# A change to a kernel

A Trainium2 kernel in Tile. Each change is traced through the code before it is run; then its result is given, and at the end why.

## The inputs

From the reference program:

~~~python
D_MODEL = 1024
BATCH = 1
SEQ = 512
DEPTH = 2
HEAD_DIM = 64
N_HEADS_MOBA = 4
N_HEADS_FOX = 4
N_HEADS_MLA = 4
N_HEADS_DIL = 4
W_MOBA = N_HEADS_MOBA * HEAD_DIM
W_FOX = N_HEADS_FOX * HEAD_DIM
W_DIL = N_HEADS_DIL * HEAD_DIM
MOBA_BLOCK = 256
MOBA_TOPK = 3
MOBA_Q_CHUNK = 64
Q_BLOCK = 128
MLA_Q_RANK = 192
MLA_KV_RANK = 128
MLA_NOPE_DIM = 64
MLA_ROPE_DIM = 32
MLA_V_DIM = 64
MLA_Q_UP = N_HEADS_MLA * (MLA_NOPE_DIM + MLA_ROPE_DIM)
MLA_KV_UP = N_HEADS_MLA * (MLA_NOPE_DIM + MLA_V_DIM)
W_MLA = N_HEADS_MLA * MLA_V_DIM
DILATED_CONFIGS = ((128, 1), (512, 4), (2048, 16))
ROPE_THETA = 10000.0
RMS_EPS = 1e-6
D_FF = -(-8 * D_MODEL // (3 * 256)) * 256
IN_SIZES = (3 * W_MOBA, 3 * W_FOX, N_HEADS_FOX, MLA_Q_RANK, MLA_KV_RANK, MLA_ROPE_DIM, 3 * W_DIL)
D_IN = 3 * W_MOBA + 3 * W_FOX + N_HEADS_FOX + MLA_Q_RANK + MLA_KV_RANK + MLA_ROPE_DIM + 3 * W_DIL
MIX_WIDTH = W_MOBA + W_FOX + W_MLA + W_DIL
kernel_name = "hybrid_parallel_heads_decoder"
def setup_inputs(seed: int = 0) -> dict:
    key = jax.random.key(seed)
    ks = jax.random.split(key, 16)
    f32 = jnp.float32
    def nrm(k, shape, fan_in):
        return jax.random.normal(k, shape, f32) * (fan_in ** -0.5)
    def gain(k, dim):
        return 1.0 + 0.02 * jax.random.normal(k, (DEPTH, dim), f32)
    x = jax.random.normal(ks[0], (BATCH, SEQ, D_MODEL), f32)
    positions = jnp.broadcast_to(jnp.arange(SEQ, dtype=jnp.int32)[None, :], (BATCH, SEQ))
    return {
        "x": x,
        "positions": positions,
        "w_in": nrm(ks[1], (DEPTH, D_MODEL, D_IN), D_MODEL),
        "b_forget": 0.1 * jax.random.normal(ks[2], (DEPTH, N_HEADS_FOX), f32),
        "g_mla_q": gain(ks[3], MLA_Q_RANK),
        "w_mla_q_up": nrm(ks[4], (DEPTH, MLA_Q_RANK, MLA_Q_UP), MLA_Q_RANK),
        "g_mla_kv": gain(ks[5], MLA_KV_RANK),
        "w_mla_kv_up": nrm(ks[6], (DEPTH, MLA_KV_RANK, MLA_KV_UP), MLA_KV_RANK),
        "w_out": nrm(ks[7], (DEPTH, MIX_WIDTH, D_MODEL), MIX_WIDTH),
        "g_pre_mix": gain(ks[8], D_MODEL),
        "g_post_mix": gain(ks[9], D_MODEL),
        "w_gate": nrm(ks[10], (DEPTH, D_MODEL, D_FF), D_MODEL),
        "w_up": nrm(ks[11], (DEPTH, D_MODEL, D_FF), D_MODEL),
        "w_down": nrm(ks[12], (DEPTH, D_FF, D_MODEL), D_FF),
        "g_pre_ffn": gain(ks[13], D_MODEL),
        "g_post_ffn": gain(ks[14], D_MODEL),
    }
def setup_inputs(seed=0):
    import zlib
    import numpy as np
    out = dict(_drawn_inputs(seed))
    spreads = {}
    factors = {'g_mla_q': 8.0, 'g_mla_kv': 7.451, 'g_post_ffn': 3.47, 'b_forget': 6.057}
    for name, (base, spread) in spreads.items():
        noise = np.random.default_rng([zlib.crc32(name.encode()), seed]).standard_normal(out[name].shape)
        drawn = base * np.exp(spread * noise) if base else spread * noise
        out[name] = __import__('jax').numpy.asarray(drawn.astype(out[name].dtype))
    for name, factor in factors.items():
        out[name] = (out[name] * factor).astype(out[name].dtype)
    return out
~~~

## The kernel

This version passes the check below.

~~~python
import math
import numpy as np
import concourse.bass as bass
import concourse.tile as tile
from concourse import mybir
from concourse._compat import with_exitstack
F32 = mybir.dt.float32
F32R = mybir.dt.float32r
I32 = mybir.dt.int32
AF = mybir.ActivationFunctionType
ALU = mybir.AluOpType
PSUM = bass.MemoryType.PSUM
P = 128
S = 512
NT = S // P
D = 1024
KD = D // P
FF = 2816
KF = FF // P
EPS = 1e-6
NEG = -1e30
C_MOBA, C_FOX, C_LAT, C_DIL = 0, 768, 1536, 1892
N_LAT = 356
NR, NTMP, NPART, WRAW, WSPL = 12, 5, 4, 5, 6
PRW = P * NT * (NT + 1) // 2
SHARE_MIX, SHARE_HEADS, SHARE_FFN = 4, 10, 2
L_CQ, L_CKV, L_KR = 4, 196, 324
K_ID, K_TRI, K_CAUSAL, K_DIL, K_SGN, K_FQ, K_FR = 0, 128, 256, 768, 1280, 1281, 1282
K_ALL = K_FR + 16
def _constants():
    c = np.zeros((P, K_ALL), np.float32)
    p = np.arange(P)
    c[:, K_ID:K_ID + P] = np.eye(P)
    c[:, K_TRI:K_TRI + P] = p[:, None] <= p[None, :]
    d = p[:, None] - np.arange(S)[None, :] + (S - P)
    c[:, K_CAUSAL:K_CAUSAL + S] = np.where(d >= 0, 0.0, NEG)
    m = (d <= 128).astype(int) + (d % 4 == 0) + (d % 16 == 0)
    c[:, K_DIL:K_DIL + S] = np.where((d >= 0) & (m > 0), np.log(np.maximum(m, 1)), NEG)
    c[:, K_SGN] = np.where(p % 64 < 32, -1.0, 1.0)
    c[:, K_FQ] = (10000.0 ** (-(p % 32) / 32.0)).astype(np.float32)
    c[:, K_FR:K_FR + 16] = (10000.0 ** (-np.arange(16) / 16.0)).astype(np.float32)
    return c
def _two_pi_parts():
    parts, rest = [], 2.0 * math.pi
    for _ in range(3):
        e = math.floor(math.log2(rest)) - 7
        v = math.floor(rest / 2.0 ** e) * 2.0 ** e
        parts.append(v)
        rest -= v
    parts.append(float(np.float32(rest)))
    return parts
def f32(ap):
    return ap.bitcast(F32)
@with_exitstack
def decoder(ctx, tc, x, positions, w_in, b_forget, g_mla_q, w_mla_q_up, g_mla_kv, w_mla_kv_up,
            w_out, g_pre_mix, g_post_mix, w_gate, w_up, w_down, g_pre_ffn, g_post_ffn, consts, out):
    nc = tc.nc
    depth = w_in.shape[0]
    keep = ctx.enter_context(tc.tile_pool(name="keep", bufs=1))
    wp = ctx.enter_context(tc.tile_pool(name="wp", bufs=1))
    small = ctx.enter_context(tc.tile_pool(name="small", bufs=8))
    ps_mm = ctx.enter_context(tc.tile_pool(name="ps_mm", bufs=3, space=PSUM))
    ps_s = ctx.enter_context(tc.tile_pool(name="ps_s", bufs=2, space=PSUM))
    ps_t = ctx.enter_context(tc.tile_pool(name="ps_t", bufs=2, space=PSUM))
    ps_o = ctx.enter_context(tc.tile_pool(name="ps_o", bufs=1, space=PSUM))
    def bank(pool, name):
        return pool.tile([P, 512], F32, name=name, tag=pool.name)
    scratch = ctx.enter_context(tc.tile_pool(name="scratch", bufs=1, space=bass.MemoryType.DRAM))
    x_mid = [scratch.tile([S, D], F32, name=f"x_mid{l}") for l in range(depth - 1)]
    def R(dt, name):
        return keep.tile([P, 512], dt, name=name, tag="ring", bufs=NR)
    def T(dt, name):
        return keep.tile([P, 512], dt, name=name, tag="temp", bufs=NTMP)
    def H(name):
        return keep.tile([P, 512], F32, name=name, tag="part", bufs=NPART)
    def slot(tag, dt, name):
        n = 6 if tag == "E" else 4
        return keep.tile([P, n, 512], dt, name=name, tag="slot" + tag)[:, 0:4, :]
    def load_x(l, t):
        xt = [R(F32, "xt") for _ in range(2)]
        src = x[0] if l == 0 else x_mid[l - 1]
        for c in range(2):
            nc.sync.dma_start(xt[c], src[t * P:(t + 1) * P, 512 * c:512 * c + 512])
        return xt
    cst = keep.tile([P, K_ALL], F32, name="cst")
    x0 = load_x(0, 0)
    nc.scalar.dma_start(cst[:, K_ID:K_TRI], consts[:, K_ID:K_TRI])
    ident = cst[:, K_ID:K_ID + P]
    tri = cst[:, K_TRI:K_TRI + P]
    ones = keep.tile([P, P], F32, name="ones")
    nc.vector.memset(ones, 1.0)
    warm = small.tile([P, 1], F32, name="warm", tag="warm", bufs=1)
    nc.scalar.activation(warm, ones[:, 0:1], AF.Square)
    mhalf = keep.tile([P, 2], F32, name="mhalf")
    nc.vector.memset(mhalf, -0.5)
    cosT = keep.tile([P, S], F32, name="cosT")
    sinT = keep.tile([P, S], F32, name="sinT")
    cosN = keep.tile([P, NT, 16], F32, name="cosN")
    sinN = keep.tile([P, NT, 16], F32, name="sinN")
    ptb = [keep.tile([P, 512], F32R, name=f"ptb{i}") for i in range(2)]
    for z in ptb:
        nc.vector.memset(f32(z[:, 0:P]), 0.0)
    def gain(src, l, queue=nc.scalar):
        g = [R(F32, "gain") for _ in range(2)]
        for c in range(2):
            queue.dma_start(g[c], src[l:l + 1, 512 * c:512 * c + 512].broadcast_to([P, 512]))
        return g
    chunk_no = [0]
    pool_share = [SHARE_MIX]
    def weights(src, shape, into=None):
        raw = wp.tile([P] + shape, F32, name="wraw", tag="wraw", bufs=WRAW)
        if into is None:
            hi = wp.tile([P] + shape, F32R, name="whi", tag="whi", bufs=WSPL)
            lo = wp.tile([P] + shape, F32R, name="wlo", tag="wlo", bufs=WSPL)
        else:
            hi, lo = into
        nc.sync.dma_start(raw, src)
        nc.scalar.copy(hi, raw)
        chunk_no[0] += 1
        if pool_share[0] and chunk_no[0] % pool_share[0] == 0:
            nc.gpsimd.tensor_tensor(lo, raw, f32(hi), op=ALU.subtract)
        else:
            nc.vector.tensor_tensor(lo, raw, f32(hi), op=ALU.subtract)
        return hi, lo
    def weights_twice(src, shape):
        raw = wp.tile([P] + shape, F32, name="wraw", tag="wraw", bufs=WRAW)
        hi = wp.tile([P] + shape, F32R, name="whi", tag="whi", bufs=WSPL)
        lo = wp.tile([P] + shape, F32R, name="wlo", tag="wlo", bufs=WSPL)
        for i in range(2):
            nc.sync.dma_start(raw[64 * i:64 * i + 64], src)
        nc.scalar.copy(hi, raw)
        nc.vector.tensor_tensor(lo[0:64], raw[0:64], f32(hi[0:64]), op=ALU.subtract)
        return hi, lo
    def w_cols(l, c0, n, k0, kn):
        return w_in[l, k0 * P:(k0 + kn) * P, c0:c0 + n].rearrange("(k p) c -> p k c", p=P)
    def weights_v(l, c0, i):
        return weights(w_cols(l, c0, 256, 2 * i, 2), [2, 256])
    last_mm = [None]
    def mm3(ps, a_hi, a_lo, b_hi, b_lo, start, stop):
        nc.tensor.matmul(ps, a_hi, b_hi, start=start, stop=False)
        nc.tensor.matmul(ps, a_hi, b_lo, start=False, stop=False)
        last_mm[0] = nc.tensor.matmul(ps, a_lo, b_hi, start=False, stop=stop)
    def pre_norm(t, xt, g, h):
        hn, r = norm_stats(xt)
        norm_scale(xt, g, hn, r)
        return norm_turn(t, norm_transpose(hn), h)
    def norm_stats(xt):
        ss = small.tile([P, 2], F32, name="ss", tag="ss")
        hn = [T(F32, "hn") for _ in range(2)]
        for j in range(2):
            square_mean(hn[j], xt[j], ss[:, j:j + 1])
        return hn, row_rstd(ss)
    def norm_scale(xt, g, hn, r):
        for j in range(2):
            nc.vector.scalar_tensor_tensor(hn[j], xt[j], r, g[j], op0=ALU.mult, op1=ALU.mult)
        return hn
    def norm_transpose(hn):
        pts = []
        for j in range(2):
            pt = bank(ps_t, "hnT")
            for k in range(4):
                nc.tensor.transpose(pt[:, k * P:(k + 1) * P], hn[j][:, k * P:(k + 1) * P], ident)
            pts.append(pt)
        return pts
    def norm_turn(t, pts, h):
        for j in range(2):
            v = pts[j].rearrange("p (k t) -> p k t", k=4)
            hi, lo = [h[i][j][:, :, t * P:(t + 1) * P] for i in range(2)]
            last = nc.scalar.copy(hi, v), nc.vector.tensor_tensor(lo, v, f32(hi), op=ALU.subtract)
        return last
    def square_mean(junk, src, ss):
        nc.scalar.activation(junk, src, AF.Square, scale=D ** -0.5, accum_out=ss)
    def row_rstd(ss):
        r = small.tile([P, 1], F32, name="rstd", tag="rstd")
        nc.gpsimd.tensor_scalar(r, ss[:, 0:1], ss[:, 1:2], EPS, op0=ALU.add, op1=ALU.add)
        nc.gpsimd.tensor_tensor(r, r, mhalf[:, 0:1], op=ALU.pow)
        return r
    def rope_tables():
        pos = T(F32, "pos")
        posn = small.tile([P, NT], F32, name="posn", tag="posn", bufs=1)
        posi = T(I32, "posi")
        posni = small.tile([P, NT], I32, name="posni", tag="posni", bufs=1)
        nc.scalar.dma_start(posi, positions[0:1, :].broadcast_to([P, S]))
        nc.scalar.dma_start(posni, positions.rearrange("o (t p) -> p (o t)", p=P))
        nc.vector.tensor_copy(pos, posi)
        nc.vector.tensor_copy(posn, posni)
        nc.vector.tensor_scalar(pos, pos, cst[:, K_FQ:K_FQ + 1], None, op0=ALU.mult)
        angn = small.tile([P, NT * 16], F32, name="angn", tag="angn", bufs=1)
        for t in range(NT):
            nc.vector.tensor_scalar(angn[:, 16 * t:16 * (t + 1)], cst[:, K_FR:K_FR + 16], posn[:, t:t + 1], None, op0=ALU.mult)
        kn = small.tile([P, NT * 16], F32, name="kn", tag="kn", bufs=1)
        magic = 1.5 * 2.0 ** 23
        pi = 3.1415925
        for ang, k, ct, st in ((angn, kn, cosN.rearrange("p t j -> p (t j)"), sinN.rearrange("p t j -> p (t j)")),
                               (pos, f32(posi), cosT, sinT)):
            nc.vector.tensor_scalar(k, ang, 1.0 / (2.0 * math.pi), magic, op0=ALU.mult, op1=ALU.add)
            nc.vector.tensor_scalar(k, k, magic, None, op0=ALU.subtract)
            for c in _two_pi_parts():
                nc.vector.scalar_tensor_tensor(ang, k, -c, ang, op0=ALU.mult, op1=ALU.add)
            nc.vector.tensor_scalar(ang, ang, pi, -pi, op0=ALU.min, op1=ALU.max)
            nc.vector.tensor_scalar(k, ang, -1.0, None, op0=ALU.mult)
            nc.vector.tensor_tensor(k, k, ang, op=ALU.max)
            nc.vector.tensor_scalar(k, k, -1.0, math.pi / 2.0, op0=ALU.mult, op1=ALU.add)
            nc.scalar.activation(ct, k, AF.Sin)
            nc.scalar.activation(st, ang, AF.Sin)
        nc.vector.tensor_scalar(sinT, sinT, cst[:, K_SGN:K_SGN + 1], None, op0=ALU.mult)
    def mixing(l, h_in, in_slots, out_slots, w_first):
        def hh(k, ts=slice(0, S)):
            return h_in[0][k // 4][:, k % 4, ts]
        def hl(k, ts=slice(0, S)):
            return h_in[1][k // 4][:, k % 4, ts]
        mix = {}
        def proj_v(c0, tag):
            w = []
            vt = new_v(tag)
            def fetch():
                w.extend(w_first if w_first and c0 == C_FOX + 512 else [weights_v(l, c0, i) for i in range(4)])
            def step(t):
                ps = bank(ps_mm, "ps_v")
                ts = slice(t * P, (t + 1) * P)
                for k in range(KD):
                    hi, lo = w[k // 2]
                    mm3(ps[:, 0:256], hh(k, ts), hl(k, ts), hi[:, k % 2, :], lo[:, k % 2, :], k == 0, k == KD - 1)
                    yield 0.33
                put_v(vt, t, ps[:, 0:256].rearrange("p (a b d) -> p a b d", a=2, b=2))
            return vt, [(None if t else fetch, lambda t=t: step(t), 2.6) for t in range(NT)]
        def new_v(tag):
            return slot(tag, F32R, "v").rearrange("p t (c d) -> p t c d", d=64)
        def put_v(vt, t, src):
            v = vt[:, t].rearrange("p (a c) d -> p a c d", a=2)
            hi, lo = v[:, :, 0:4:3, :], v[:, :, 1:3, :]
            nc.scalar.copy(hi, src)
            nc.vector.tensor_tensor(lo, src, f32(hi), op=ALU.subtract)
        def fetch_T(c0):
            return [weights(w_cols(l, c0, P, 4 * i, 4), [4, P]) for i in range(2)]
        def proj_T(w):
            ps = bank(ps_mm, "ps_qk")
            for i in range(2):
                hi, lo = w[i]
                for j in range(4):
                    k = 4 * i + j
                    mm3(ps, hi[:, j, :], lo[:, j, :], hh(k), hl(k), k == 0, k == KD - 1)
                    yield 0.65
            return ps
        def rope(ps, scale):
            a = T(F32, "rope_a")
            b = T(F32, "rope_b")
            nc.scalar.mul(a, ps, scale)
            for i in range(4):
                o = i ^ 1
                nc.sync.dma_start(b[32 * o:32 * o + 32, :], a[32 * i:32 * i + 32, :])
            nc.vector.tensor_tensor(a, a, cosT, op=ALU.mult)
            nc.gpsimd.tensor_tensor(b, b, sinT, op=ALU.mult)
            nc.vector.tensor_tensor(a, a, b, op=ALU.add)
            return a
        def q_pair(src, scale):
            r = []
            for i in range(2):
                q = R(F32R, "q_stk")
                own, oth = slice(64 * i, 64 * i + 64), slice(64 - 64 * i, 128 - 64 * i)
                nc.scalar.mul(q[own], src[own], scale)
                nc.vector.scalar_tensor_tensor(q[oth], src[own], scale, f32(q[own]), op0=ALU.mult, op1=ALU.subtract)
                r.append(q)
            return r
        def k_pair(src):
            r = []
            kl = R(F32R, "kl_stk")
            for i in range(2):
                kh = R(F32R, "kh_stk")
                own, oth = slice(64 * i, 64 * i + 64), slice(64 - 64 * i, 128 - 64 * i)
                nc.scalar.copy(kh[own], src[own])
                nc.scalar.copy(kh[oth], src[own])
                nc.vector.tensor_tensor(kl[own], src[own], f32(kh[own]), op=ALU.subtract)
                r.append((kh, kl[own]))
            return r
        def proj_qk(c0, rotary):
            passes = {}
            q = {}
            w = {}
            def fetch(j):
                w[j] = fetch_T(c0 + P * (2 * (j % 2) + j // 2))
            def step_q(i):
                ps = yield from proj_T(w[2 * i])
                q[i] = q_pair(rope(ps, 0.125), 1.0) if rotary else q_pair(ps, 0.125)
            def step_k(i):
                ps = yield from proj_T(w[2 * i + 1])
                for j, (kh, kl) in enumerate(k_pair(rope(ps, 1.0) if rotary else ps)):
                    passes[2 * i + j] = [(q[i][j], kh), (q[i][j][64 * j:64 * j + 64], kl)]
            return passes, [(lambda j=j: fetch(j), lambda j=j: (step_k if j % 2 else step_q)(j // 2), 5.2) for j in range(4)]
        units_done = [0]
        half_mix = {}
        def attention(e0, tag, passes, vt, bias, spans, outer):
            units = [(h, sp) for sp in spans for h in range(4)] if outer else [(h, sp) for h in range(4) for sp in spans]
            return [(attend(e0, tag, h, sp[0], sp[1], passes, vt, bias), sum(sp) * (sp[1] - sp[0]) + sp[1], lambda h=h: h in passes)
                    for h, sp in units]
        def run(steps):
            for fetch, go, _ in steps:
                if fetch:
                    fetch()
                for _ in go():
                    pass
        def weave(parts):
            steps = [st for _, fill in parts for st in fill]
            def stream():
                for fetch, go, _ in steps:
                    if fetch:
                        fetch()
                    yield from go()
            work = stream()
            owed = [0.0]
            def spend(cost):
                owed[0] += cost
                while owed[0] > 0:
                    got = next(work, None)
                    if got is None:
                        owed[0] = 0.0
                        return
                    owed[0] -= got
            plan = []
            for units, fill in parts:
                rate = sum(f[2] for f in fill) / sum(u[1] for u in units)
                plan += [(gen, rate * weight, ready) for gen, weight, ready in units]
            def begin(i):
                while not plan[i][2]():
                    owed[0] -= next(work)
                next(plan[i][0])
            begin(0)
            for i, (gen, cost, _) in enumerate(plan):
                if i + 1 < len(plan):
                    begin(i + 1)
                for _ in gen:
                    spend(cost / 2)
            spend(1e9)
        def attend(e0, tag, h, qa, qb, passes, vt, bias):
            neg = small.tile([P, NT], F32, name="neg", tag="neg", bufs=3)
            e = e0 + h // 2
            nq = qb - qa
            den = small.tile([P, nq], F32, name="den", tag="den", bufs=4)
            pr = keep.tile([P, PRW], F32, name="pr", tag="pr", bufs=2)
            offs = {}
            off = 0
            for qt in range(qa, qb):
                nk = (qt + 1) * P
                ps = bank(ps_s, "ps_s")
                w = max(256, nk)
                n = len(passes[h])
                for i, (a, b) in enumerate(passes[h]):
                    nc.tensor.matmul(ps[:, 0:w], a[:, qt * P:(qt + 1) * P], b[:, 0:w], start=i == 0, stop=i == n - 1)
                p = pr[:, off:off + nk]
                nc.vector.tensor_tensor_reduce(p, ps[:, 0:nk], bias(h, qt, p), scale=-1.0, scalar=3e38,
                                               op0=ALU.add, op1=ALU.min, accum_out=neg[:, qt:qt + 1])
                nc.scalar.activation(p, p, AF.Exp, bias=neg[:, qt:qt + 1], scale=-1.0, accum_out=den[:, qt - qa:qt - qa + 1])
                offs[qt] = off
                off += nk
            nc.vector.reciprocal(den, den)
            for qt in range(qa, qb):
                p = pr[:, offs[qt]:offs[qt] + (qt + 1) * P]
                nc.gpsimd.tensor_scalar(p, p, den[:, qt - qa:qt - qa + 1], 1.0, op0=ALU.mult, op1=ALU.mult)
            yield
            ncol = (qb - qa) * P
            po = bank(ps_o, "ps_o")
            ops = {}
            def turn(blocks, hi, lo):
                pt = bank(ps_t, "pT")
                for i, (kt, qt) in enumerate(blocks):
                    nc.tensor.transpose(pt[:, i * P:(i + 1) * P], pr[:, offs[qt] + kt * P:offs[qt] + (kt + 1) * P], ident)
                n = len(blocks) * P
                nc.scalar.copy(hi, pt[:, 0:n])
                nc.vector.tensor_tensor(lo, pt[:, 0:n], f32(hi), op=ALU.subtract)
            def weigh(kt):
                mh, ml, o = ops[kt]
                v = vt[:, kt, 2 * h:2 * h + 2, :].rearrange("p a d -> p (a d)")
                nc.tensor.matmul(o, v, mh, start=kt == 0, stop=False)
                nc.tensor.matmul(o, v, ml, start=False, stop=kt == qb - 1)
            def turn_last():
                hi, lo = ptb
                turn([(qb - 1, qb - 1), (qb - 2, qb - 2), (qb - 2, qb - 1)], hi[:, P:512], lo[:, P:512])
                o = po[:, ncol - 256:ncol]
                ops[qb - 1] = (hi[:, 0:256], lo[:, 0:256], o)
                ops[qb - 2] = (hi[:, 256:512], lo[:, 256:512], o)
            units_done[0] += 1
            bufs = [[pta[:, 2 * j + i, :] for i in range(2)] for j in range(2)]
            if nq == 4:
                for kt in (0, 1):
                    n = (4 - kt) * P
                    hi, lo = [z[:, 0:n] for z in bufs[kt]]
                    turn([(kt, qt) for qt in range(kt, 4)], hi, lo)
                    ops[kt] = (hi, lo, po[:, kt * P:512])
            elif qa > 0:
                hi, lo = bufs[units_done[0] % 2]
                turn([(kt, qt) for kt in (0, 1) for qt in (qa, qa + 1)], hi, lo)
                for kt in (0, 1):
                    ops[kt] = (hi[:, 256 * kt:256 * kt + 256], lo[:, 256 * kt:256 * kt + 256], po[:, 0:ncol])
            if nq == 2:
                turn_last()
            yield
            if nq == 4:
                turn_last()
            if qb > 2:
                weigh(0)
                weigh(1)
                yield
            for kt in range(qb - 2, qb):
                weigh(kt)
            cols = slice(qa * P, qb * P)
            own, oth = slice(64 * (h % 2), 64 * (h % 2) + 64), slice(64 - 64 * (h % 2), 128 - 64 * (h % 2))
            if h % 2 == 0:
                half_mix[e, qa] = (H("mixf"), H("mixt"))
            mf, mt = half_mix[e, qa]
            nc.scalar.copy(mt[own, 0:ncol], po[oth, 0:ncol])
            nc.vector.tensor_tensor(mf[own, 0:ncol], po[own, 0:ncol], mt[own, 0:ncol], op=ALU.add)
            if h % 2 == 1:
                if e0 not in mix:
                    m = slot(tag, F32R, "mix")
                    for i in range(2):
                        mix[e0 + i] = (m[:, 2 * i, :], m[:, 2 * i + 1, :])
                mh, ml = mix[e]
                nc.scalar.copy(mh[:, cols], mf[:, 0:ncol])
                nc.gpsimd.tensor_tensor(ml[:, cols], mf[:, 0:ncol], f32(mh[:, cols]), op=ALU.subtract)
        def window(col):
            return lambda h, qt, tmp: cst[:, col + (NT - 1 - qt) * P:col + S]
        vt_fox, steps = proj_v(C_FOX + 512, out_slots[0])
        latq = slot(out_slots[3], F32, "lat")
        lat = [latq[:, t, :] for t in range(NT)]
        steps[0][0]()
        lat_hi = keep.tile([P, KD, N_LAT], F32R, name="lat_hi", tag="slotE")
        lat_lo = [slot(s, F32R, "lat_lo") for s in out_slots[1:3]]
        wl = [weights(w_in[l, k * P:(k + 1) * P, C_LAT:C_LAT + N_LAT], [N_LAT],
                      into=(lat_hi[:, k, :], lat_lo[k // 4][:, k % 4, 0:N_LAT])) for k in range(KD)]
        for t in range(NT):
            for _ in steps[t][1]():
                pass
            ps = bank(ps_mm, "ps_lat")
            ts = slice(t * P, (t + 1) * P)
            for k in range(KD):
                mm3(ps[:, 0:N_LAT], hh(k, ts), hl(k, ts), *wl[k], k == 0, k == KD - 1)
            nc.scalar.copy(lat[t][:, 0:N_LAT], ps[:, 0:N_LAT])
        fox_passes, fox_qk = proj_qk(C_FOX, False)
        run(fox_qk[:1])
        if l == 0:
            with tc.issue_after(normed[0].ins):
                nc.scalar.dma_start(cst[:, K_TRI:], consts[:, K_TRI:])
        bf = small.tile([P, 4], F32, name="bf", tag="bf", bufs=1)
        nc.sync.dma_start(bf, b_forget[l:l + 1, :].broadcast_to([P, 4]))
        fg = small.tile([P, NT, 4], F32, name="fg", tag="fg", bufs=1)
        ab = small.tile([P, NT, 4], F32, name="ab", tag="fab", bufs=1)
        ex = small.tile([P, NT, 4], F32, name="ex", tag="fex", bufs=1)
        up = small.tile([P, NT, 4], F32, name="up", tag="fup", bufs=1)
        for t in range(NT):
            nc.vector.tensor_tensor(fg[:, t, :], lat[t][:, 0:4], bf, op=ALU.add)
        nc.vector.tensor_scalar(ab, fg, -1.0, None, op0=ALU.mult)
        nc.vector.tensor_tensor(ab, ab, fg, op=ALU.min)
        nc.scalar.activation(ex, ab, AF.Exp)
        nc.vector.tensor_scalar(up, ex, 1.0, None, op0=ALU.add)
        nc.vector.tensor_scalar(ab, up, -1.0, None, op0=ALU.add)
        nc.vector.tensor_tensor(ex, ex, ab, op=ALU.subtract)
        nc.scalar.activation(ab, up, AF.Ln)
        nc.vector.reciprocal(up, up)
        nc.vector.tensor_tensor(ex, ex, up, op=ALU.mult)
        nc.vector.tensor_tensor(ab, ab, ex, op=ALU.add)
        nc.vector.tensor_scalar(fg, fg, 0.0, None, op0=ALU.min)
        nc.vector.tensor_tensor(fg, fg, ab, op=ALU.subtract)
        ncb = {}
        def fox_bias(h, qt, tmp):
            if h not in ncb:
                ncb[h] = T(F32, "ncb")
                nc.sync.dma_start(ncb[h].rearrange("p (t q) -> p t q", q=P),
                                  ncd.rearrange("(t h) q -> h t q", h=4)[h:h + 1].broadcast_to([P, NT, P]))
            nk = (qt + 1) * P
            nc.vector.scalar_tensor_tensor(tmp, ncb[h][:, 0:nk], cum[:, qt, h:h + 1], window(K_CAUSAL)(h, qt, tmp),
                                           op0=ALU.add, op1=ALU.add)
            return tmp
        if l == 0:
            with tc.issue_after(normed[0].ins), tc.issue_after(normed[1].ins):
                rope_tables()
        gq = keep.tile([P, 192], F32, name="gq", tag="gq", bufs=1)
        gkv = keep.tile([P, P], F32, name="gkv", tag="gkv", bufs=1)
        nc.sync.dma_start(gq, g_mla_q[l:l + 1, :].broadcast_to([P, 192]))
        nc.sync.dma_start(gkv, g_mla_kv[l:l + 1, :].broadcast_to([P, P]))
        jk = T(F32, "jk")
        pq0, pq1 = bank(ps_t, "cq0T"), bank(ps_t, "cq1T")
        pkv = bank(ps_s, "ckvT")
        for t in range(NT):
            ss = small.tile([P, 2], F32, name="ss2", tag="ss2")
            zq, zkv = lat[t][:, L_CQ:L_CKV], lat[t][:, L_CKV:L_KR]
            nc.scalar.activation(jk[:, 0:192], zq, AF.Square, accum_out=ss[:, 0:1])
            nc.scalar.activation(jk[:, 192:320], zkv, AF.Square, accum_out=ss[:, 1:2])
            r = small.tile([P, 2], F32, name="r2", tag="r2")
            nc.gpsimd.tensor_scalar(r[:, 0:1], ss[:, 0:1], 1.0 / 192, EPS, op0=ALU.mult, op1=ALU.add)
            nc.gpsimd.tensor_scalar(r[:, 1:2], ss[:, 1:2], 1.0 / 128, EPS, op0=ALU.mult, op1=ALU.add)
            nc.gpsimd.tensor_tensor(r, r, mhalf, op=ALU.pow)
            nc.vector.scalar_tensor_tensor(zq, zq, r[:, 0:1], gq, op0=ALU.mult, op1=ALU.mult)
            nc.vector.scalar_tensor_tensor(zkv, zkv, r[:, 1:2], gkv, op0=ALU.mult, op1=ALU.mult)
            ts = slice(t * P, (t + 1) * P)
            nc.tensor.transpose(pq0[:, ts], lat[t][:, L_CQ:L_CQ + P], ident)
            nc.tensor.transpose(pq1[0:64, ts], lat[t][:, L_CQ + P:L_CKV], ident)
            nc.tensor.transpose(pkv[:, ts], zkv, ident)
        def split(src, rows=P):
            hi, lo = R(F32R, "sp_hi"), R(F32R, "sp_lo")
            nc.scalar.copy(hi[0:rows], src)
            nc.vector.tensor_tensor(lo[0:rows], src, f32(hi[0:rows]), op=ALU.subtract)
            return hi[0:rows], lo[0:rows]
        q0, kvT = split(pq0), split(pkv)
        q1 = R(F32R, "q1_stk")
        nc.scalar.copy(q1[0:64], pq1[0:64])
        nc.vector.tensor_tensor(q1[64:128], pq1[0:64], f32(q1[0:64]), op=ALU.subtract)
        run(fox_qk[1:2])
        wq0 = weights(w_mla_q_up[l, 0:P, :], [384])
        wq1 = weights_twice(w_mla_q_up[l, P:192, :], [384])
        wkv = weights(w_mla_kv_up[l], [512])
        nat = keep.tile([P, 8, 4, 96], F32, name="nat", tag="slotE")
        qn = [nat[:, t] for t in range(NT)]
        kn = [nat[:, NT + t] for t in range(NT)]
        vt_mla = new_v(out_slots[1])
        def rope_nat(x1, x2, c, s, o1, o2, t1):
            nc.vector.tensor_tensor(o1, x1, c, op=ALU.mult)
            nc.vector.tensor_tensor(t1, x2, s, op=ALU.mult)
            nc.vector.tensor_tensor(o1, o1, t1, op=ALU.subtract)
            nc.vector.tensor_tensor(o2, x2, c, op=ALU.mult)
            nc.vector.tensor_tensor(t1, x1, s, op=ALU.mult)
            nc.vector.tensor_tensor(o2, o2, t1, op=ALU.add)
        rk = small.tile([P, NT, 32], F32, name="rk", tag="rk", bufs=1)
        t4 = small.tile([P, NT, 16], F32, name="t4", tag="t4", bufs=1)
        kr = latq[:, :, L_KR:N_LAT]
        rope_nat(kr[:, :, 0:16], kr[:, :, 16:32], cosN, sinN, rk[:, :, 0:16], rk[:, :, 16:32], t4)
        for t in range(NT):
            ts = slice(t * P, (t + 1) * P)
            ps = bank(ps_mm, "ps_qup")
            mm3(ps[:, 0:384], q0[0][:, ts], q0[1][:, ts], wq0[0], wq0[1], True, False)
            nc.tensor.matmul(ps[:, 0:384], q1[:, ts], wq1[0], start=False, stop=False)
            nc.tensor.matmul(ps[:, 0:384], q1[0:64, ts], wq1[1][0:64], start=False, stop=True)
            qr = small.tile([P, 4, 32], F32, name="qr", tag="qr", bufs=2)
            t1 = small.tile([P, 4, 16], F32, name="t1", tag="t1", bufs=2)
            pv = ps[:, 0:384].rearrange("p (h d) -> p h d", h=4)
            nc.scalar.mul(qn[t][:, :, 0:64], pv[:, :, 0:64], 96.0 ** -0.5)
            nc.scalar.mul(qr, pv[:, :, 64:96], 96.0 ** -0.5)
            rope_nat(qr[:, :, 0:16], qr[:, :, 16:32], cosN[:, t, None, :].to_broadcast([P, 4, 16]),
                     sinN[:, t, None, :].to_broadcast([P, 4, 16]), qn[t][:, :, 64:80], qn[t][:, :, 80:96], t1)
            ps = bank(ps_mm, "ps_kvup")
            mm3(ps, kvT[0][:, ts], kvT[1][:, ts], wkv[0], wkv[1], True, True)
            kv = ps.rearrange("p (h c d) -> p h c d", h=4, c=2)
            nc.scalar.copy(kn[t][:, :, 0:64], kv[:, :, 0, :])
            put_v(vt_mla, t, ps.rearrange("p (a b c d) -> p a b c d", a=2, b=2, c=2)[:, :, :, 1, :])
            nc.vector.tensor_copy(kn[t][:, :, 64:96], rk[:, t, None, :].to_broadcast([P, 4, 32]))
        pta = slot(out_slots[3], F32R, "pta")
        mla_passes = {}
        def mla_head(h):
            qk = []
            for src in (qn, kn):
                pt = bank(ps_t, "natT")
                for t in range(NT):
                    nc.tensor.transpose(pt[0:96, t * P:(t + 1) * P], src[t][:, h, :], ident)
                qk.append(split(pt[0:96], 96))
            (qh, ql), (kh, kl) = qk
            mla_passes[h] = [(qh, kh), (ql, kh), (qh, kl)]
            yield 0.9
        heads = [(None, lambda h=h: mla_head(h), 0.9) for h in range(4)]
        vt_moba, v_moba = proj_v(C_MOBA + 512, out_slots[2])
        moba_passes, moba_qk = proj_qk(C_MOBA, True)
        dil_passes, dil_qk = proj_qk(C_DIL, True)
        psc = bank(ps_s, "ps_cum")
        fgs = fg.rearrange("p t h -> p (t h)")
        for u in range(NT):
            nc.tensor.matmul(psc[:, 4 * u:16], ones if u else tri, fgs[:, 0:16 - 4 * u], start=u == 0, stop=u == NT - 1)
        cum = small.tile([P, NT, 4], F32, name="cum", tag="cum", bufs=1)
        ncum = small.tile([P, NT, 4], F32, name="ncum", tag="ncum", bufs=1)
        pv = psc[:, 0:16].rearrange("p (t h) -> p t h", h=4)
        nc.vector.tensor_copy(cum, pv)
        nc.vector.tensor_scalar(ncum, pv, -1.0, None, op0=ALU.mult)
        ncd = scratch.tile([NT * 4, P], F32, name="ncd", tag="ncd", bufs=2)
        nc.sync.dma_start(ncd.rearrange("c p -> p c"), ncum.rearrange("p t h -> p (t h)"))
        run(heads[:1])
        vt_dil, v_dil = proj_v(C_DIL + 512, "E")
        causal = window(K_CAUSAL)
        early, late = [2, 3, 4, 5, 0, 1], [6, 7]
        wo = {}
        xt = []
        gains = []
        h2 = []
        park = {}
        def fetch_early(c):
            room = [None] * len(early)
            if c == 0:
                q = [slot(out_slots[i], F32R, "wearly") for i in (0, 1)]
                room = [(a[:, 2 * i, :], a[:, 2 * i + 1, :]) for a in q for i in range(2)] + [None] * 2
            for e, into in zip(early, room):
                wo[e, c] = weights(w_out[l, e * P:(e + 1) * P, 512 * c:512 * c + 512], [512], into=into)
        def fetch_late(c):
            q = slot(in_slots[1 + 2 * c], F32R, "wlate")
            for i, e in enumerate(late):
                wo[e, c] = weights(w_out[l, e * P:(e + 1) * P, 512 * c:512 * c + 512], [512],
                                   into=(q[:, 2 * i, :], q[:, 2 * i + 1, :]))
        def project(t, c, es):
            ts = slice(t * P, (t + 1) * P)
            ps = bank(ps_mm, "ps_out")
            for i, e in enumerate(es):
                mm3(ps, mix[e][0][:, ts], mix[e][1][:, ts], *wo[e, c], i == 0, i == len(es) - 1)
                yield 0.65
            return ps
        def parked(t, c):
            if c == 0:
                if not park:
                    park["q"] = slot(in_slots[2], F32, "park")
                park[t, c] = park["q"][:, t, :]
            else:
                park[t, c] = keep.tile([P, PRW], F32, name="park", tag="pr", bufs=2)[:, 0:512]
            return park[t, c]
        def step_first(t, c, es):
            ps = yield from project(t, c, es)
            nc.scalar.copy(parked(t, c), ps)
        def close(t, ys):
            ss = small.tile([P, 2], F32, name="ssp", tag="ssp")
            for c in range(2):
                jk = T(F32, "jk2")
                square_mean(jk, ys[c], ss[:, c:c + 1])
                nc.vector.tensor_tensor(park[t, c], ys[c], gains[0][c], op=ALU.mult)
            r = row_rstd(ss)
            for c in range(2):
                nc.vector.scalar_tensor_tensor(xt[t][c], park[t, c], r, xt[t][c], op0=ALU.mult, op1=ALU.add)
            hn, r = norm_stats(xt[t])
            norm_scale(xt[t], gains[1], hn, r)
            def turn(behind):
                with tc.issue_after(behind.ins):
                    norm_turn(t, norm_transpose(hn), h2)
            turns.append(turn)
        turns = []
        def prepare():
            gains.extend([gain(g_post_mix, l), gain(g_pre_ffn, l)])
            xt.extend(load_x(l, t) for t in range(NT))
            h2.extend(new_h(out_slots))
            fetch_early(1)
        def step_last(t):
            ps = yield from project(t, 1, early + late)
            parked(t, 1)
            close(t, [park[t, 0], ps])
        def step_close(t):
            for c in range(2):
                ps = yield from project(t, c, late)
                nc.vector.tensor_tensor(park[t, c], ps, park[t, c], op=ALU.add)
            close(t, [park[t, 0], park[t, 1]])
        def fetch_first():
            fetch_late(0)
            fetch_late(1)
        fox = attention(2, "M0", fox_passes, vt_fox, fox_bias, [(0, NT)], False)
        mla = attention(4, "M1", mla_passes, vt_mla, causal, [(0, NT)], False)
        moba = attention(0, "M2", moba_passes, vt_moba, causal, [(0, NT)], False)
        dil = attention(6, in_slots[0], dil_passes, vt_dil, window(K_DIL), [(0, 2), (2, 4)], True)
        pool_share[0] = SHARE_HEADS
        weave([(fox, fox_qk[2:] + v_moba + heads[1:]),
               (mla, moba_qk[:2] + v_dil),
               (moba, moba_qk[2:] + dil_qk[:1] + [(lambda: fetch_early(0), lambda: iter(()), 0)] + dil_qk[1:]),
               (dil[0:4], [(fetch_first, lambda: step_first(2, 0, early), 3.9), (None, lambda: step_first(3, 0, early), 3.9)]),
               (dil[4:8], [(None, lambda: step_first(0, 0, early + late), 5.2), (None, lambda: step_first(1, 0, early + late), 5.2),
                           (prepare, lambda: step_last(0), 5.2), (None, lambda: step_last(1), 5.2),
                           (None, lambda: step_first(2, 1, early), 5.1)])])
        run([(None, lambda: step_first(3, 1, early), 0)])
        turns[0](last_mm[0])
        run([(None, lambda: step_close(2), 0)])
        turns[1](last_mm[0])
        run([(None, lambda: step_close(3), 0)])
        return xt, h2, turns[2:]
    def ffn(l, xt, h, turns, f_slots, after):
        fq = []
        for tag in f_slots + ["M0", "M1"]:
            q = slot(tag, F32, "f")
            fq += [q[:, i, :] for i in range(4)]
        def w_of(src, j, into=(None, None)):
            cs = slice(j * P, (j + 1) * P)
            return [weights(src[l, 4 * i * P:4 * (i + 1) * P, cs].rearrange("(k p) c -> p k c", p=P), [4, P], into=into[i])
                    for i in range(2)]
        def block(ps, w, hs):
            for k in range(KD):
                hi, lo = w[k // 4]
                mm3(ps[:, hs], hi[:, k % 4, :], lo[:, k % 4, :], h[0][k // 4][:, k % 4, hs], h[1][k // 4][:, k % 4, hs],
                    k == 0, k == KD - 1)
        pool_share[0] = SHARE_FFN
        room = keep.tile([P, 6, 512], F32R, name="w_half", tag="slotE")
        room = [room[:, i, :].rearrange("p (k c) -> p k c", c=P) for i in range(4)]
        halves = [(bank(ps_mm, "ps_g"), w_of(w_gate, 0)), (bank(ps_mm, "ps_u"), w_of(w_up, 0)),
                  (bank(ps_mm, "ps_g"), w_of(w_gate, 1)), (bank(ps_o, "ps_u"), w_of(w_up, 1, (room[0:2], room[2:4])))]
        for hs in (slice(0, 256), slice(256, 512)):
            for i, (ps, w) in enumerate(halves):
                block(ps, w, hs)
                if i % 2 == 1 and turns:
                    turns.pop(0)(last_mm[0])
        pool_share[0] = 0
        for j in range(KF):
            if j < 2:
                (pg, _), (pu, _) = halves[2 * j:2 * j + 2]
            else:
                wg, pg = w_of(w_gate, j), bank(ps_mm, "ps_g")
                block(pg, wg, slice(0, 512))
                wu, pu = w_of(w_up, j), bank(ps_mm, "ps_u")
                block(pu, wu, slice(0, 512))
            f = fq[j]
            nc.scalar.activation(f, pg, AF.Silu)
            nc.vector.tensor_tensor(f, f, pu, op=ALU.mult)
        tail = 4
        gpost = gain(g_post_ffn, l)
        acc = [[bank(p, "ps_d") for p in ps] for ps in ((ps_t, ps_t), (ps_s, ps_s), (ps_mm, ps_mm), (ps_mm, ps_o))]
        def load(j, into=None, w_into=(None, None)):
            fh, fl = into or (T(F32R, "fh"), T(F32R, "fl"))
            nc.scalar.copy(fh, fq[j])
            nc.vector.tensor_tensor(fl, fq[j], f32(fh), op=ALU.subtract)
            return fh, fl, [weights(w_down[l, j * P:(j + 1) * P, 512 * c:512 * c + 512], [512], into=w_into[c]) for c in range(2)]
        def step(t, j, fh, fl, w, cs=(0, 1)):
            ts = slice(t * P, (t + 1) * P)
            for c in cs:
                mm3(acc[t][c], fh[:, ts], fl[:, ts], w[c][0], w[c][1], j == 0, j == KF - 1)
        for j in range(KF - tail):
            ops = load(j)
            for t in range(NT):
                step(t, j, *ops)
        room = [q[:, i, :] for tag in ("M2", f_slots[0], f_slots[3]) for q in [slot(tag, F32R, "tail")] for i in range(4)]
        ops = [load(KF - tail + i, room[2 * i:2 * i + 2], (room[8:10], room[10:12]) if i == tail - 1 else (None, None))
               for i in range(tail)]
        for t in range(NT):
            for c in range(2):
                for i in range(tail):
                    step(t, KF - tail + i, *ops[i], cs=(c,))
            y = [R(F32, "y") for _ in range(2)]
            ss = small.tile([P, 2], F32, name="ssp", tag="ssp")
            for c in range(2):
                jk = T(F32, "jk3")
                square_mean(jk, acc[t][c], ss[:, c:c + 1])
                nc.vector.tensor_tensor(y[c], acc[t][c], gpost[c], op=ALU.mult)
            r = row_rstd(ss)
            for c in range(2):
                nc.vector.scalar_tensor_tensor(xt[t][c], y[c], r, xt[t][c], op0=ALU.mult, op1=ALU.add)
            after(t)
    def new_h(slots):
        tiles = [slot(s, F32R, "h") for s in slots]
        return (tiles[0:2], tiles[2:4])
    set_a, set_b = ["0", "1", "2", "3"], ["4", "5", "6", "7"]
    g = gain(g_pre_mix, 0, nc.sync)
    h = new_h(set_a)
    xt = {0: x0}
    w_first = []
    with tc.manual_schedule(engines={mybir.EngineType.Activation, mybir.EngineType.DVE, mybir.EngineType.Pool}):
        st, tr = {}, {}
        for o in "s0 a0 w0 w1 t0 s1 w2 w3 a1 s2 t1 a2 s3 t2 a3 t3".split():
            t = int(o[1])
            if o[0] == "s":
                if t:
                    xt[t] = load_x(0, t)
                st[t] = norm_stats(xt[t])
            elif o[0] == "a":
                tr[t] = norm_transpose(norm_scale(xt[t], g, *st[t]))
            elif o[0] == "w":
                w_first.append(weights_v(0, C_FOX + 512, t))
            else:
                normed = norm_turn(t, tr[t], h)
    for l in range(depth):
        pool_share[0] = SHARE_MIX
        xt, h, turns = mixing(l, h, set_a, set_b, w_first if l == 0 else None)
        nxt = []
        def after(t):
            dst = out[0] if l + 1 == depth else x_mid[l]
            for c in range(2):
                nc.sync.dma_start(dst[t * P:(t + 1) * P, 512 * c:512 * c + 512], xt[t][c])
            if l + 1 < depth:
                if not nxt:
                    nxt.append(gain(g_pre_mix, l + 1))
                    nxt.append(new_h(set_b))
                pre_norm(t, xt[t], nxt[0], nxt[1])
        ffn(l, xt, h, turns, set_a, after)
        if nxt:
            h = nxt[1]
        set_a, set_b = set_b, set_a
_INS = ["x", "positions", "w_in", "b_forget", "g_mla_q", "w_mla_q_up", "g_mla_kv", "w_mla_kv_up", "w_out",
        "g_pre_mix", "g_post_mix", "w_gate", "w_up", "w_down", "g_pre_ffn", "g_post_ffn"]
def kernel(**inputs):
    import concourse.bacc as bacc
    from concourse.bass_utils import run_bass_kernel_spmd
    nc = bacc.Bacc("TRN2", target_bir_lowering=False, num_devices=1)
    arrays, args = {}, []
    named = [(n, np.ascontiguousarray(inputs[n])) for n in _INS] + [("consts", _constants())]
    for name, a in named:
        arrays[f"in_{name}_dram"] = a
        args.append(nc.dram_tensor(f"in_{name}_dram", a.shape, mybir.dt.from_np(a.dtype), kind="ExternalInput").ap())
    o = nc.dram_tensor("out_0_dram", (1, S, D), F32, kind="ExternalOutput").ap()
    with tile.TileContext(nc) as tc:
        decoder(tc, *args, o)
    r = run_bass_kernel_spmd(nc, [arrays], core_ids=[0])
    return r.results[0]["out_0_dram"]
~~~

## The check

Each version is built for the chip and then run in the instruction-level simulator with its race detector on. The run must end, and the outputs must be finite and agree with the reference within bounds. A version can fail by a data race, a semaphore race, a deadlock, NaN or inf, wrong values, a read of memory that it has not written, or a refusal by the build. The simulator fills memory that was never written with NaN and refuses most reads of bytes that still belong to an earlier tile. Tile gives a tile its slot at its first write; tiles of one tag take their slots in the order in which the code first writes them, while other ready work may be reordered; a deadlock over slots is found when the kernel is built.

## Change 1, to the kernel above

~~~diff
--- before.py
+++ after.py
@@ -21,7 +21,8 @@
 NEG = -1e30
 C_MOBA, C_FOX, C_LAT, C_DIL = 0, 768, 1536, 1892
 N_LAT = 356
-NR, NTMP, NPART, WRAW, WSPL = 12, 5, 4, 5, 6
+NR, NTMP, NPART, WRAW, WSPL = 12, 4, 2, 5, 6
+NKL = 2
 PRW = P * NT * (NT + 1) // 2
 SHARE_MIX, SHARE_HEADS, SHARE_FFN = 4, 10, 2
 L_CQ, L_CKV, L_KR = 4, 196, 324
@@ -100,6 +101,11 @@
     ptb = [keep.tile([P, 512], F32R, name=f"ptb{i}") for i in range(2)]
     for z in ptb:
         nc.vector.memset(f32(z[:, 0:P]), 0.0)
+    klz = [[keep.tile([P, 512], F32R, name=f"klz{i}{j}") for j in range(NKL)] for i in range(2)]
+    klz_turn = [0]
+    for i in range(2):
+        for z in klz[i]:
+            nc.gpsimd.memset(f32(z[64 - 64 * i:128 - 64 * i]), 0.0)
     def gain(src, l, queue=nc.scalar):
         g = [R(F32, "gain") for _ in range(2)]
         for c in range(2):
@@ -264,14 +270,16 @@
             return r
         def k_pair(src):
             r = []
-            kl = R(F32R, "kl_stk")
+            turn = klz_turn[0] % NKL
+            klz_turn[0] += 1
             for i in range(2):
                 kh = R(F32R, "kh_stk")
+                kl = klz[i][turn]
                 own, oth = slice(64 * i, 64 * i + 64), slice(64 - 64 * i, 128 - 64 * i)
                 nc.scalar.copy(kh[own], src[own])
                 nc.scalar.copy(kh[oth], src[own])
                 nc.vector.tensor_tensor(kl[own], src[own], f32(kh[own]), op=ALU.subtract)
-                r.append((kh, kl[own]))
+                r.append((kh, kl))
             return r
         def proj_qk(c0, rotary):
             passes = {}
@@ -285,7 +293,7 @@
             def step_k(i):
                 ps = yield from proj_T(w[2 * i + 1])
                 for j, (kh, kl) in enumerate(k_pair(rope(ps, 1.0) if rotary else ps)):
-                    passes[2 * i + j] = [(q[i][j], kh), (q[i][j][64 * j:64 * j + 64], kl)]
+                    passes[2 * i + j] = [(q[i][j], kh), (q[i][j], kl)]
             return passes, [(lambda j=j: fetch(j), lambda j=j: (step_k if j % 2 else step_q)(j // 2), 5.2) for j in range(4)]
         units_done = [0]
         half_mix = {}
@@ -473,8 +481,8 @@
         if l == 0:
             with tc.issue_after(normed[0].ins), tc.issue_after(normed[1].ins):
                 rope_tables()
-        gq = keep.tile([P, 192], F32, name="gq", tag="gq", bufs=1)
-        gkv = keep.tile([P, P], F32, name="gkv", tag="gkv", bufs=1)
+        gains_lat = R(F32, "gqkv")
+        gq, gkv = gains_lat[:, 0:192], gains_lat[:, 192:320]
         nc.sync.dma_start(gq, g_mla_q[l:l + 1, :].broadcast_to([P, 192]))
         nc.sync.dma_start(gkv, g_mla_kv[l:l + 1, :].broadcast_to([P, P]))
         jk = T(F32, "jk")
~~~

### Trace

1. The hunks, in order.
 - Constants: `NTMP` 5 to 4 (tag "temp"), `NPART` 4 to 2 (tag "part"), new `NKL = 2`.
 - Setup: four fixed F32R tiles `klz{i}{j}` of [128, 512], a counter `klz_turn`, and GpSimd memsets of half of each tile.
 - `k_pair`: `kl` comes from `klz[i][turn]` instead of the ring, and the whole tile is returned.
 - `step_k`: the second pass contracts over all 128 partitions.
 - Latent gains: `gq` and `gkv` become columns 0:192 and 192:320 of one ring tile.

2. Space. The change adds 4 x 2048 = 8192 bytes and drops 2048 (temp), 4096 (part), 768 (gq) and 512 (gkv), a net +768, so the total is added up, with sizes rounded to 32 bytes per partition.
 - `keep`: cst 5216, ones 512, mhalf 32, cosT and sinT 4096, cosN and sinN 512, ptb 4096, making 14464. Ring 24576, temp 8192, part 4096, slots 0 to 7 65536, M0 to M2 24576, E 12288, pr 10240, klz 8192. Sum 172160.
 - `wp`: 5 x 2048 + 12 x 2048 = 34816.
 - `small`: warm 32, ss 256, rstd 256, posn and posni 64, angn and kn 512, neg 96, den 128, bf 32, fg/fab/fex/fup 256, ss2 and r2 512, rk 512, t4 256, qr 1024, t1 512, cum and ncum 128, ssp 256. Sum 4832.
 - Total 211808. The Trainium skill's SBUF page gives 224 KiB less a 16 KiB descriptor scratch, 212992 bytes. It fits with about 1,200 to spare, a thin margin. Keeping separate gq and gkv would have given 213088, which is over.

3. Are the zero halves the right ones? For i=0, `z[64 - 64 * i:128 - 64 * i]` is 64:128, and `own` in `k_pair` is 0:64. For i=1 the memset covers 0:64 and `own` is 64:128. So every partition is written, once by the memset and then by `nc.vector.tensor_tensor(kl[own], ...)`, before the matmul reads the full tile. Columns run 0:512 in both. The memset writes through `f32(...)` into an F32R tile, which is also how `ptb` gets the zeros that a matmul reads. GpSimd writes SBUF here, not PSUM, so the engine is legal.

4. Values of the widened pass. `q[own]` holds the rounded query and `q[oth]` its residue. `(q[i][j], kl)` contracts own by kl, as before, plus residue by exact zero. The residue is finite, so the extra term is 0. Together with `(q, kh)`, where `kh` holds the key in both halves, the result equals the earlier sum.

5. Can a klz tile be overwritten before its last reader is emitted? Calls per layer: fox k0 turn 0, fox k1 turn 1, moba k0 turn 0, moba k1 turn 1, dil k0 turn 0, dil k1 turn 1. All QK matmuls of a unit come before the first `yield` of `attend`, that is, in `begin`.
 - moba k0 sits in the mla fill, after all four fox units have begun.
 - moba k1 is filler of the moba part or is pulled by `begin(moba2)`; fox heads 2 and 3 are long past.
 - dil k0 ends about 20.8 into a 31.2 moba fill, spread at 7.8 per unit, so within moba unit 2. Moba heads 0 and 1 have begun already.
 - dil k1 ends at about 31.2, and moba head 3 begins at 15.6.
 - Dil's second span reads both turns up to its last unit. The next rewrite is fox k0 of layer 1, after the whole weave.
 Six calls per layer leave the turn at 0 again. Every rewrite follows its readers in program order, so Tile's dependency tracking orders the write after the read.

6. `NPART = 2`: can two pairs of mix tiles be live? `half_mix[e, qa] = (H("mixf"), H("mixt"))` happens at even h, and the last use is at odd h. The part after the first `yield` of unit i runs out in `for _ in gen` before unit i+1 goes past its first part. For dil the order is heads 0 to 3 on (0,2), then heads 0 to 3 on (2,4), so the keys (6,0), (7,0), (6,2), (7,2) follow one another. A new pair waits for the GpSimd subtract of the previous one, which depends on nothing later. No cycle; less overlap.

7. `NTMP = 4`: the hard place is the deferred `turn`, which keeps `hn`. close(0): jk2 x2, then hn0 x2. close(1): jk2 x2 in the other two slots; these are junk, released after their write, and hn1 takes them. Four live. `step_first(3, 1, early)` takes no temp tile, and `turns[0]` then frees hn0. close(2) uses those two slots for jk2 and then hn2; `turns[1]` frees hn1; close(3) likewise. `turns[2:]` run in the FFN's first half-pass, before `load` asks for fh and fl. Would slots handed out strictly in rotation block? With five slots hn1's second tile would already land on hn0's first and wait for `turns[0]`, but Tile describes allocation from a free pool; four then suffice.

8. Other temp users. In the opening order s0 a0 ... s1, hn0 is done at a0 before s1 writes; later pairs follow suit. `rope_tables` holds pos and posi. Fox holds up to four `ncb`, each read only in a unit's first part, and the fox fill takes no temp tile. Rope holds a and b. The FFN holds fh and fl for two j. All stay within four.

9. The ring with `gqkv`. At that point fox q holds 2; gqkv makes 3; splits and q1_stk 5 more, 8; fox kh 2, 10 of 12. gqkv's last readers are the `zq` and `zkv` scalings of t=3, emitted before the splits. Its DMA waits at most for norm tiles whose work depends only on earlier DMAs. Later needs shrink: each k_pair takes 2 ring tiles, not 3, so `prepare` (4 gains + 8 xt = 12) has to wait for 8 dil tiles rather than 10. The mla heads 1 to 3 still need 12 after mla0 has begun, as emitted before; the fill costs have not changed.

10. The two gain DMAs write disjoint columns, and the reads take the matching ones: 192 for `zq`, 128 for `zkv`. `gains_lat` does not collide with the list `gains` by name.

11. Weighing. No fault found. The riskiest new access is the reuse of `klz[i][turn]` with only two turns, closed by `begin`, which emits all QK reads of a head before a k_pair two calls later. Next comes the space margin of about 1,200 bytes, which holds under the stated limit. The forecast is that the version builds and agrees with the reference.

Verdict before the run: it passes the check (chance of passing: 89 in 100).

### Result

The version passed the check. It also gave the right result on a Trainium2 chip.

## Why change 1 passed

A near version deadlocked:

~~~text
DeadlockException: Deadlock detected!
Tile y_5825 (needed by I-5830, InstTensorTensor from kernel.py::734) is waiting for a slot of tag 'ring' of pool 'keep' (bufs=10); all of that tag's slots are held by gain_5014, gain_5015, xt_2879, xt_2880, xt_2883, xt_2884, xt_2887, xt_2888, xt_2891, xt_2892.
Tile whi_6471 (needed by I-6474, InstTensorCopy from kernel.py::124) is waiting for a slot of tag 'whi' (without tag= or offset=, a tile's tag is its name) of pool 'wp' (bufs=6); all of that tag's slots are held by whi_6068, whi_6074, whi_6080, whi_6086, whi_6339, whi_6345.
[cut]
~~~

From that version to this one:

~~~diff
--- before.py
+++ after.py
@@ -22,5 +22,5 @@
 C_MOBA, C_FOX, C_LAT, C_DIL = 0, 768, 1536, 1892
 N_LAT = 356
-NR, NTMP, NPART, WRAW, WSPL = 10, 5, 2, 5, 6
+NR, NTMP, NPART, WRAW, WSPL = 12, 4, 2, 5, 6
 NKL = 2
 PRW = P * NT * (NT + 1) // 2
@@ -482,6 +482,6 @@
             with tc.issue_after(normed[0].ins), tc.issue_after(normed[1].ins):
                 rope_tables()
-        gq = keep.tile([P, 192], F32, name="gq", tag="gq", bufs=1)
-        gkv = keep.tile([P, P], F32, name="gkv", tag="gkv", bufs=1)
+        gains_lat = R(F32, "gqkv")
+        gq, gkv = gains_lat[:, 0:192], gains_lat[:, 192:320]
         nc.sync.dma_start(gq, g_mla_q[l:l + 1, :].broadcast_to([P, 192]))
         nc.sync.dma_start(gkv, g_mla_kv[l:l + 1, :].broadcast_to([P, P]))
~~~

The ring could most easily break at the end of the FFN. There `gain(g_post_ffn, l)` holds 2 tiles, the four `xt` pairs hold 8, and `y = [R(F32, "y") for _ in range(2)]` asks for 2 more: 12 in the written order, exactly `NR`. Each `y` tile is written from `gpost`, and only afterwards does its `xt` update read it, so no `xt` pair can be released before the first `y` tile has a slot.

The near version has `NR` at 10. Its message shows this state: tag 'ring' (bufs=10) held by two gain and eight xt tiles, with `y_5825` waiting. The `whi` wait is likely a consequence, since the message is cut.

With 12, layer 0 also passes. After the first `xt` update the two `y` slots can go to the next `g_pre_mix` gains, and the finished `xt` pair, once normalised and stored, makes room for the next `y`.

The second differing hunk puts `gqkv` on the ring, but its last readers come long before the FFN. It is not among the holders and does not cause the deadlock.

The deciding rule comes from code and message: tiles that must be live together must not exceed a tag's slots. The build found the near deadlock, so that version gave no program. The passing version was also right on a chip.

The trace in hindsight. The forecast was right. Steps 3 to 7 close the zero halves, the two-turn reuse and the smaller part and temp counts; step 2 recounts to 211808 bytes, about 1,200 spare.

Step 9 is too broad in "Later needs shrink": the FFN still asks for 2 gains + 8 xt + 2 y = 12 ring tiles in the written order, the whole of `NR`. The trace counts `prepare` but not this place, where the near version stopped.

`prepare` itself is less tight than its 12: `close(3)` multiplies by `gains[0]` before it reads `xt[3]`, which can free two slots.

Step 7 rests on allocation from a free pool, as Tile is described, and the pass agrees. The result settles the space and slot doubts.

To carry over. When a change retunes the slot counts of shared tags or moves tiles onto one, count the tiles live together at every later user, including phases the diff leaves alone, such as this FFN's gains, `xt` and `y`.
